# A change to a kernel

A Trainium2 kernel in Tile for eight cores. Each change is traced through the code before it is run; then its result is given, and at the end why.

## The inputs

From the reference program:

~~~python
D_MODEL = 1024
BATCH = 1
SEQ = 256
DEPTH = 2
CHUNK = 64
N_A_LAYERS = DEPTH // 2
N_B_LAYERS = DEPTH - N_A_LAYERS
A_HEADS = 8
A_HEAD_DIM = D_MODEL // A_HEADS
B_HEADS = 16
B_HEAD_DIM = D_MODEL // B_HEADS
LEFT_CHUNKS = 8
BAND = (LEFT_CHUNKS + 1) * CHUNK
REL_MIN = -(CHUNK - 1)
REL_MAX = 256
N_REL = REL_MAX - REL_MIN + 1
ATTN_SCALE = B_HEAD_DIM ** -0.5
N_GROUPS = 4
EXPERTS_PER_GROUP = 8
N_EXPERTS = N_GROUPS * EXPERTS_PER_GROUP
TOP_K = 2
D_EXPERT = 512
MOE_BLOCK = 256
D_PLE = 256
EPS = 1e-6
NEG_INF = -1e30
kernel_name = "yoco_hgrn2_chunkattn_hiermoe"
_drawn_inputs = setup_float32
def setup_float32(seed: int = 0) -> dict:
    key = jax.random.key(0)
    ks = jax.random.split(key, 24)
    f32 = jnp.float32
    D, F, E, G = D_MODEL, D_EXPERT, N_EXPERTS, N_GROUPS
    def nrm(k, shape, scale):
        return jax.random.normal(k, shape, f32) * scale
    def gain(k, shape):
        return 1.0 + 0.05 * jax.random.normal(k, shape, f32)
    return {
        "x": nrm(ks[0], (BATCH, SEQ, D), 1.0),
        "p": nrm(ks[1], (DEPTH, BATCH, SEQ, D_PLE), 1.0),
        "a_w_in": nrm(ks[2], (N_A_LAYERS, D, 4 * D), D ** -0.5),
        "a_lb_logits": nrm(ks[3], (N_A_LAYERS + 1, D), 0.1),
        "a_out_norm": gain(ks[4], (N_A_LAYERS, D)),
        "a_w_o": nrm(ks[5], (N_A_LAYERS, D, D), D ** -0.5),
        "kv_norm": gain(ks[6], (D,)),
        "w_kv": nrm(ks[7], (D, 2 * D), D ** -0.5),
        "b_w_q": nrm(ks[8], (N_B_LAYERS, D, D), D ** -0.5),
        "b_rel_bias": nrm(ks[9], (N_B_LAYERS, B_HEADS, N_REL), 0.5),
        "b_w_o": nrm(ks[10], (N_B_LAYERS, D, D), D ** -0.5),
        "norm_mix": gain(ks[11], (DEPTH, D)),
        "norm_ffn": gain(ks[12], (DEPTH, D)),
        "norm_ple": gain(ks[13], (DEPTH, D)),
        "moe_w_group": nrm(ks[14], (DEPTH, D, G), D ** -0.5),
        "moe_b_group": nrm(ks[15], (DEPTH, G), 0.01),
        "moe_w_expert": nrm(ks[16], (DEPTH, D, E), D ** -0.5),
        "moe_b_expert": nrm(ks[17], (DEPTH, E), 0.01),
        "moe_w_gate": nrm(ks[18], (DEPTH, E, D, F), D ** -0.5),
        "moe_w_up": nrm(ks[19], (DEPTH, E, D, F), D ** -0.5),
        "moe_w_down": nrm(ks[20], (DEPTH, E, F, D), F ** -0.5),
        "ple_w_proj": nrm(ks[21], (DEPTH, D_PLE, D), D_PLE ** -0.5),
        "ple_w_gate": nrm(ks[22], (DEPTH, D, D), D ** -0.5),
        "final_norm": gain(ks[23], (D,)),
    }
def setup_float32(seed=0):
    import zlib
    import numpy as np
    out = dict(_drawn_inputs(seed))
    spreads = {}
    factors = {'kv_norm': 3.638, 'norm_ple': 3.227, 'moe_b_group': 8.0, 'moe_b_expert': 5.076}
    for name, (base, spread) in spreads.items():
        noise = np.random.default_rng([zlib.crc32(name.encode()), seed]).standard_normal(out[name].shape)
        drawn = base * np.exp(spread * noise) if base else spread * noise
        out[name] = __import__('jax').numpy.asarray(drawn.astype(out[name].dtype))
    for name, factor in factors.items():
        out[name] = (out[name] * factor).astype(out[name].dtype)
    return out
def setup_inputs():
    return {k: jnp.asarray(v).astype(jnp.bfloat16) for k, v in setup_float32(0).items()}
~~~

## The kernel

This version passes the check below. Parts that the changes do not touch are left out, as marked.

~~~python
from contextlib import ExitStack
import concourse.bass as bass
from concourse import mybir
AX8 = ("core_a", "core_b", "hbm")
BF = mybir.dt.bfloat16
HF = mybir.dt.float16
FR = mybir.dt.float32r
F32 = mybir.dt.float32
ALU = mybir.AluOpType
AF = mybir.ActivationFunctionType
X = mybir.AxisListType.X
GROUPS = [list(range(8))]
EPS = 1e-6
D = 1024
WBUFS = 15
SHARE = {
    "snd": "xs", "snd1": "xs", "rcv": "xn0", "rcv1": "xn0", "oQall": "hT0", "wp1": "junk",
    "wq1": "winf", "wk1": "winq", "wv1": "winv", "wg0": "wino", "wob": "woa",
    "p0": "sig", "p0T": "lnf", "pp0": "k0", "pp1": "gc", "x2Q": "eg", "jQa": "l2", "jQb": "l2",
    "eQ": "et", "x3Q": "so", "ep0": "rso", "x2T": "xT", "x3T": "xTa", "xTb": "xT", "qkv": "S",
    "x2b": "kt", "oQ": "at", "x2QT": "sq0", "xmy": "oT0", "tp0": "v0", "oT1": "ki", "kT": "qd",
    "esm": "eb", "wn": "hid", "oall": "xb",
}
FLIGHT = 3300.0
def input_shard_spec():
    return {
        "a_lb_logits": (None, AX8),
        "a_out_norm": (None, AX8),
        "a_w_o": (None, None, AX8),
        "b_w_q": (None, None, AX8),
        "b_w_o": (None, None, AX8),
        "b_rel_bias": (None, AX8, None),
        "moe_w_gate": (None, AX8, None, None),
        "moe_w_up": (None, AX8, None, None),
        "moe_w_down": (None, AX8, None, None),
    }
class K:
    def __init__(self, tc, ins, outs, es):
        self.tc, self.nc, self.ins, self.out = tc, tc.nc, ins, outs[0]
        self.cp = es.enter_context(tc.sbuf_pool(name="cp", bufs=1))
        self.wk = es.enter_context(tc.sbuf_pool(name="wk", bufs=1))
        self.wp = es.enter_context(tc.sbuf_pool(name="wp", bufs=WBUFS))
        self.ps = es.enter_context(tc.psum_pool(name="ps", bufs=4))
        self.ps2 = es.enter_context(tc.psum_pool(name="ps2", bufs=2))
        self.bulk = []
        self.cost = []
        self.n = 0
        self.n_x = 0
        self.tab = None
    def uid(self, s):
        self.n += 1
        return f"{s}_{self.n}"
    def c(self, shape, dt, name):
        return self.cp.tile(shape, dt, name=name, tag=SHARE.get(name, name))
    def p1(self, shape, dt=F32):
        return self.ps.tile(shape, dt, name=self.uid("p1"), tag="p1")
    def p2(self, shape, dt=F32):
        return self.ps2.tile(shape, dt, name=self.uid("p2"), tag="p2")
    def w(self, shape, dt, tag):
        return self.wk.tile(shape, dt, name=self.uid(tag), tag=SHARE.get(tag, tag))
    def load(self, out, in_):
        tc = self.tc
        d = self.nc.sync.dma_start(out=out, in_=in_)
        if self.bulk:
            tc.add_manual_dep(d.ins, self.bulk[-1].ins.name, mybir.DependencyInfo(mybir.DependencyClass.NoSync, mybir.DependencyReason.DATA), reason="order")
        n = 1
        for q in out.shape:
            n *= q
        run = out.shape[-1] * 2
        cost = max(n * 2 / 330.0 * (2 if run < 512 else 1), 60.0)
        fly = cost
        for k in range(len(self.bulk) - 1, -1, -1):
            fly += self.cost[k]
            if (fly > FLIGHT and len(self.bulk) - k >= 4) or len(self.bulk) - k >= 8:
                tc.add_manual_dep(d.ins, self.bulk[k].ins.name, mybir.DependencyInfo(mybir.DependencyClass.Sync, mybir.DependencyReason.DATA), reason="flight")
                break
        self.cost.append(cost)
        self.bulk.append(d)
        return d
    def mm(self, out, lhsT, rhs, start, stop, **kw):
        return self.nc.tensor.matmul(out, lhsT, rhs, start=start, stop=stop, **kw)
    def tr(self, out, in_):
        n = in_.shape[0]
        idn = self.ident if in_.dtype == BF else self.identh
        return self.nc.tensor.transpose(out, in_, idn[0:n, 0:n])
    def act(self, out, in_, func, **kw):
        a = self.nc.scalar.activation(out, in_, func, **kw)
        if self.tab is not None:
            self.order(self.tab, a)
        return a
    def order(self, a, b):
        self.tc.add_manual_dep(b.ins, a.ins.name, mybir.DependencyInfo(mybir.DependencyClass.NoSync, mybir.DependencyReason.DATA), reason="order")
    def table(self, name, after=None):
        t = self.nc.scalar.preload_act_table_set(name)
        if after is not None:
            self.order(after, t)
        self.tab = t
    def sigm(self, out, in_, scale):
        u = self.w([128, in_.shape[-1]], F32, "sgu%d" % in_.shape[-1])
        self.act(u[:], in_, AF.Exp, scale=scale)
        self.act(u[:], u[:], AF.Ln, bias=1.0)
        self.act(out, u[:], AF.Exp, scale=-1.0)
    def rsqrt(self, out, in_, n):
        t = self.w(list(in_.shape), F32, "rsq%d" % in_.shape[-1])
        self.act(t[:], in_, AF.Ln, scale=1.0 / n, bias=self.epst[0 : in_.shape[0], :])
        self.act(out, t[:], AF.Exp, scale=-0.5)
    def gather_all(self, dst, src, pat):
        with self.tc.collective(replica_groups=GROUPS, shared_outs=[dst], sems=1) as cc:
            (r,) = cc.sems
            inc = cc.remote_dma_broadcast_einops(dst, src, remote_sem=r, repeat=pat)
            cc.wait_inc(r, inc, acquire=[dst])
    def all_to_all(self, dst, src, pat):
        with self.tc.collective(replica_groups=GROUPS, shared_outs=[dst], sems=1) as cc:
            (r,) = cc.sems
            inc = cc.remote_dma_broadcast_einops(dst, src, remote_sem=r, rearrange=pat)
            cc.wait_inc(r, inc, acquire=[dst])
    def setup(self):
        nc, ins = self.nc, self.ins
# ... lines 119 to 121 left out
        pid = self.pid_sp
# ... lines 123 to 127 left out
        def row8(ap, r0, n):
            nc.scalar.dma_start(out=rows[r0 : r0 + n, :], in_=ap)
# ... lines 130 to 137 left out
        for j, nm in ((1, "f"), (0, "q"), (2, "v"), (3, "o")):
# ... lines 139 to 145 left out
        self.wr, self.rb = [], []
# ... lines 147 to 161 left out
        g.affine_select(out=ident[:], in_=ones[:], pattern=[[-1, 128]], compare_op=ALU.is_equal, fill=0.0, base=0, channel_multiplier=1)
        identh = self.identh = c([128, 128], HF, "identh")
        nc.vector.tensor_copy(identh[:], ident[:])
        jrev = self.jrev = c([128, 128], BF, "jrev")
        g.affine_select(out=jrev[:], in_=ones[:], pattern=[[1, 128]], compare_op=ALU.is_equal, fill=0.0, base=-127, channel_multiplier=1)
        ust = self.ust = c([128, 128], BF, "ust")
        g.affine_select(out=ust[:], in_=ones[:], pattern=[[1, 128]], compare_op=ALU.is_gt, fill=0.0, base=0, channel_multiplier=-1)
# ... lines 169 to 174 left out
        io = self.iota = c([128, 32], F32, "iota")
        g.iota(io[:], pattern=[[1, 32]], base=-1000, channel_multiplier=0, allow_small_or_imprecise_dtypes=True)
        ktz = self.ktz = c([128, 4, 128], HF, "ktz")
        nc.gpsimd.memset(ktz[:], 0.0)
        qz = self.qz = c([128, 2, 256], HF, "qz")
        nc.gpsimd.memset(qz[:], 0.0)
        E = self.E = c([128, 2, 32], HF, "E")
        nc.vector.memset(E[:], 0.0)
        e16 = c([128, 16], F32, "e16")
        nc.vector.tensor_reduce(e16[:], ident[:].rearrange("p (R a) -> p a R", a=16), axis=X, op=ALU.add)
        nc.vector.tensor_copy(E[:, 0, 0:16], e16[:])
        nc.vector.tensor_copy(E[:, 1, 16:32], e16[:])
# ... lines 187 to 192 left out
        vec = self.vec = c([128, 64], F32, "vec")
        nc.vector.tensor_copy(vec[:], pr[:])
        self.gmix = [vec[:, 0:8], vec[:, 8:16]]
        self.gffn = [vec[:, 16:24], vec[:, 24:32]]
        self.gple = [vec[:, 32:40], vec[:, 40:48]]
        self.gkv = vec[:, 48:56]
        self.onorm = vec[:, 56:57]
        lb = self.lb = c([128, 4], F32, "lb")
        t = c([128, 2], F32, "lbt")
        nc.vector.tensor_sub(t[:, 0:1], vec[:, 58:59], vec[:, 57:58])
        self.act(t[:, 1:2], t[:, 0:1], AF.Exp)
        self.act(t[:, 1:2], t[:, 1:2], AF.Ln, bias=1.0)
        self.act(lb[:, 0:1], t[:, 1:2], AF.Exp, scale=-1.0)
        nc.vector.tensor_sub(lb[:, 1:2], t[:, 0:1], t[:, 1:2])
    def fold(self, w, g, n):
        self.nc.gpsimd.tensor_tensor(w.bitcast(HF), w, g.unsqueeze(2).to_broadcast([128, 8, n]), op=ALU.mult)
    def moe_loads(self, l):
        ins = self.ins
        gt, dn = [], []
        for k in range(8):
            t = self.wp.tile([128, 4, 2, 512], BF, name=f"wg{l}_{k}", tag="w")
            for j, nm in enumerate(("moe_w_gate", "moe_w_up")):
                for h in range(2):
                    self.load(t[:, 2 * h : 2 * h + 2, j, :], ins[nm][l, 2 * h : 2 * h + 2, 128 * k : 128 * (k + 1), :].rearrange("e p f -> p e f"))
            gt.append(t)
        for f in range(4):
            t = self.wp.tile([128, 4, D], BF, name=f"wd{l}_{f}", tag="w")
            for e in range(4):
                self.load(t[:, e, :], ins["moe_w_down"][l, e, 128 * f : 128 * (f + 1), :])
            dn.append(t)
        return gt, dn
    def mid_loads(self):
        nc, ins, pid = self.nc, self.ins, self.pid_sp
        pk = lambda ap: ap.rearrange("(r p) c -> p r c", p=128)
        self.p0 = self.c([128, 2, 256], BF, "p0")
        self.load(self.p0[:], ins["p"][0, 0].rearrange("(i p) k -> p i k", p=128))
        self.wp0 = self.c([128, 2, 128], BF, "wp0")
        self.load(self.wp0[:], pk(ins["ple_w_proj"][0, :, bass.ds(pid * 128, 128)]))
        self.wg0 = self.c([128, 8, 128], BF, "wg0")
        self.load(self.wg0[:], pk(ins["ple_w_gate"][0, :, bass.ds(pid * 128, 128)]))
        self.wqkv = [self.c([128, 8, 128], BF, nm) for nm in ("wq1", "wk1", "wv1")]
        self.load(self.wqkv[0][:], pk(ins["b_w_q"][0]))
        self.load(self.wqkv[1][:], pk(ins["w_kv"][:, bass.ds(pid * 128, 128)]))
        self.load(self.wqkv[2][:], pk(ins["w_kv"][:, bass.ds(pid * 128 + D, 128)]))
        self.wob = self.c([128, 8, 128], BF, "wob")
        self.load(self.wob[:], pk(ins["b_w_o"][0]))
        self.H = []
        rb = ins["b_rel_bias"][0]
        for h in range(2):
            h0 = self.c([128, 128], BF, f"h0{h}")
            h1 = self.c([128, 128], BF, f"h1{h}")
            nc.vector.memset(h0[0:64, 0:64], -1e30)
            def win(start, np_, nt):
                a = rb[h, start : start + 1]
                return bass.AP(a.tensor, a.offset, [[1, np_], [1, nt]])
            self.load(h0[64:128, :], win(0, 64, 128))
            self.load(h0[0:64, 64:128], win(0, 64, 64))
            self.load(h1[:], win(64, 128, 128))
            nc.vector.tensor_scalar(h0[:], h0[:], 8.0, None, op0=ALU.mult)
            nc.vector.tensor_scalar(h1[:], h1[:], 8.0, None, op0=ALU.mult)
            self.H.append((h0, h1))
        self.pm = self.c([32, 256], BF, "pm")
        self.load(self.pm[:], ins["p"][1, 0, bass.ds(pid * 32, 32), :])
        self.fold(self.wg0[:], self.gple[0], 128)
        self.fold(self.wqkv[0][:], self.gmix[1], 128)
        self.fold(self.wqkv[1][:], self.gkv, 128)
        self.fold(self.wqkv[2][:], self.gkv, 128)
    def mid_pre(self):
        nc = self.nc
        pt = self.p1([128, 2, 256], BF)
        for i in range(2):
            for k in range(2):
                self.tr(pt[:, k, 128 * i : 128 * (i + 1)], self.p0[:, i, 128 * k : 128 * (k + 1)])
        p0T = self.c([128, 2, 256], HF, "p0T")
        nc.vector.tensor_copy(p0T[:], pt[:])
        pp = self.p1([128, 2, 128])
        for i in range(2):
            for k in range(2):
                self.mm(pp[:, i, :], p0T[:, k, 128 * i : 128 * (i + 1)], self.wp0[:, k, :], k == 0, k == 1)
        self.pp0 = self.c([128, 2, 128], F32, "pp0")
        nc.vector.tensor_copy(self.pp0[:], pp[:])
        pmt = self.p1([128, 2, 32], BF)
        for k in range(2):
            self.tr(pmt[:, k, :], self.pm[:, 128 * k : 128 * (k + 1)])
        self.pmT = self.c([128, 2, 32], HF, "pmT")
        nc.vector.tensor_copy(self.pmT[:], pmt[:])
    def tail_loads(self):
        ins, nc = self.ins, self.nc
        self.wg1 = []
        for hf in range(2):
            t = self.wp.tile([128, 4, D], BF, name=f"wg1_{hf}", tag="w")
            for q in range(4):
                r = 4 * hf + q
                self.load(t[:, q, :], ins["ple_w_gate"][1, 128 * r : 128 * (r + 1), :])
            self.wg1.append(t)
        self.wp1 = self.c([128, 2, D], BF, "wp1")
        self.load(self.wp1[:], ins["ple_w_proj"][1].rearrange("(k p) c -> p k c", p=128))
        self.fnQ = self.c([128, 256], BF, "fnQ")
        for j in range(4):
            nc.sync.dma_start(out=self.fnQ[32 * j : 32 * (j + 1), :], in_=ins["final_norm"][256 * j : 256 * (j + 1)].partition_broadcast(32))
    def tail_pre(self):
        pp = self.p1([128, 256])
        for k in range(2):
            for j in range(4):
                self.mm(pp[32 * j : 32 * (j + 1), :], self.pmT[:, k, :], self.wp1[:, k, 256 * j : 256 * (j + 1)], k == 0, k == 1)
        self.pp1 = self.c([128, 256], F32, "pp1")
        self.nc.vector.tensor_copy(self.pp1[:], pp[:])
    def hgrn(self):
# ... lines 301 to 306 left out
        rs = c([128, 2], F32, "rs0")
        self.rsqrt(rs[:], ss[:], D)
        xn = c([128, 2, D], HF, "xn0")
        hT = c([128, 8, 256], HF, "hT0")
# ... lines 311 to 319 left out
        wf, wq, wv, wo = self.win
        def projT(w):
            p = self.p1([128, 256])
            for r in range(8):
                self.mm(p[:], w[:, r, :], hT[:, r, :], r == 0, r == 7)
            return p
        pf = projT(wf)
        pq = projT(wq)
        pv = self.p1([128, 2, 128])
# ... lines 329 to 331 left out
        po = projT(wo)
# ... lines 333 to 337 left out
        l2 = c([128, 256], F32, "l2")
        self.act(l2[:], u[:], AF.Ln, bias=1.0)
        lnf = c([128, 256], F32, "lnf")
# ... lines 341 to 349 left out
        ki = c([128, 256], FR, "ki")
        self.act(ki[:], z[:], AF.Exp, scale=-1.0, bias=self.lb[:, 1:2])
        self.act(v[:], pv[:], AF.Copy)
        qd = c([128, 256], FR, "qd")
        nc.vector.tensor_tensor(qd[:], pq[:], eg[:].rearrange("p c t -> p (c t)"), op=ALU.mult)
        kt = c([128, 256], HF, "kt")
        nc.vector.tensor_tensor(kt[:].rearrange("p (c t) -> p c t", c=4), ki[:].bitcast(F32).rearrange("p (c t) -> p c t", c=4), eg[:, :, 63:64].to_broadcast([128, 4, 64]), op=ALU.mult)
        pk = self.p1([128, 2, 128], HF)
# ... lines 358 to 363 left out
        at = c([128, 2, 128], HF, "at")
# ... lines 365 to 371 left out
        S = c([128, 3, 128], F32, "S")
# ... lines 373 to 384 left out
        so = c([128, 256], F32, "so")
# ... lines 386 to 391 left out
        rso = c([128, 256], F32, "rso")
        self.rsqrt(rso[:], pss[:], 128)
        t1 = c([128, 256], F32, "t1")
        nc.vector.scalar_tensor_tensor(t1[:], pO[:], self.onorm, so[:], op0=ALU.mult, op1=ALU.mult)
        oT = c([128, 256], HF, "oT0")
# ... lines 397 to 400 left out
        self.xT = c([128, 256], F32, "xT")
        nc.vector.tensor_copy(self.xT[:], px[:])
        return oT
    def share_x(self, xT, name):
        nc, c = self.nc, self.c
        pay = c([128, 258], HF, "pay" + name)
        nc.scalar.activation(pay[:, 0:256], xT[:], AF.Copy)
        sq = self.w([128, 256], HF, "sqs")
        nc.vector.tensor_tensor(sq[:], xT[:], xT[:], op=ALU.mult)
        pp = self.p1([128, 2])
        for i in range(2):
            self.mm(pp[:, i : i + 1], sq[:, 128 * i : 128 * (i + 1)], self.ones[:, 0:1], True, True)
        nc.vector.tensor_copy(pay[:, 256:258].bitcast(BF), pp[:])
        xall = self.wk.tile([128, 8, 258], HF, name="xall" + name, tag="xall" + "ab"[self.n_x % 2])
        self.n_x += 1
        self.gather_all(xall[:], pay[:], "R p f -> S p R f")
        ss = c([128, 2], F32, "ssx" + name)
        nc.vector.tensor_reduce(ss[:], xall[:, :, 256:258].bitcast(BF).rearrange("p r i -> p i r"), axis=X, op=ALU.add)
        rs = c([128, 2], F32, "rsx" + name)
        self.rsqrt(rs[:], ss[:], D)
        return xall, rs
    def out_proj(self, oT, wo, xT, name):
        nc, c = self.nc, self.c
        oall = self.wk.tile([128, 8, 256], HF, name="oall" + name, tag="xb")
        self.gather_all(oall[:], oT[:], "R p f -> S p R f")
        p = self.p1([128, 256])
        for r in range(8):
            self.mm(p[:], wo[:, r, :], oall[:, r, :], r == 0, r == 7)
        xn = c([128, 256], F32, "xT" + name)
        nc.vector.tensor_tensor(xn[:], p[:], xT[:], op=ALU.add)
        return xn
    def moe(self, l, xall, rs, gt, dn):
        nc, c, w = self.nc, self.c, self.w
        v = nc.vector
        pl = self.p1([128, 2, 36])
# ... lines 436 to 438 left out
        xb = self.wk.tile([128, 2, D], HF, name=f"xb{l}", tag="xb")
# ... lines 440 to 444 left out
        L = w([128, 2, 36], F32, "L")
# ... lines 446 to 459 left out
        M = w([128, 2, 32], F32, "M")
# ... lines 461 to 463 left out
        pp = self.p1([128, 2, 4])
# ... lines 465 to 469 left out
        last = self.act(ld[:], ld[:], AF.Exp)
# ... lines 471 to 475 left out
        XeT = c([128, 8, 128], HF, "XeT")
        for hf in range(2):
# ... lines 478 to 495 left out
        for i in range(2):
            self.tr(pst[:, 128 * i : 128 * (i + 1)], selg[:, i, :])
        selT = c([128, 256], HF, "selT")
        self.act(selT[:], pst[:], AF.Copy)
        pG = self.p2([128, 2, 512])
        for k in range(8):
            for j in range(2):
                for e in range(4):
                    self.mm(pG[32 * e : 32 * e + 32, j, :], XeT[:, k, 32 * e : 32 * e + 32], gt[k][:, e, j, :], k == 0, k == 7)
        eb = w([128, 512], F32, "eb")
        self.table("silu_and_others", last)
        last = self.act(eb[:], pG[:, 0, :], AF.Silu)
        self.table("natural_log_exp_and_others", last)
        hid = w([128, 512], HF, "hid")
        v.tensor_tensor(hid[:], pG[:, 1, :], eb[:], op=ALU.mult)
        ph = self.p1([128, 4, 128], HF)
        for f in range(4):
            self.tr(ph[:, f, :], hid[:, 128 * f : 128 * (f + 1)])
        hT = w([128, 4, 128], HF, "hT")
        v.tensor_copy(hT[:], ph[:])
        pY = self.p2([128, 2, 512])
        for f in range(4):
            for hf in range(2):
                for e in range(4):
                    self.mm(pY[32 * e : 32 * e + 32, hf, :], hT[:, f, 32 * e : 32 * e + 32], dn[f][:, e, 512 * hf : 512 * (hf + 1)], f == 0, f == 3)
        Y = w([128, 2, 512], HF, "Y")
        self.act(Y[:, 0, :], pY[:, 0, :], AF.Copy)
        v.tensor_copy(Y[:, 1, :], pY[:, 1, :])
        return Y, selT
    def combine0(self, Y, selT, xT):
        nc, c = self.nc, self.c
        snd = c([128, 8, 256], HF, "snd")
        Yf = Y[:].rearrange("p a b -> p (a b)")
        for q in range(4):
            p = self.p1([128, 2, 256])
            for u in range(2):
                r = 2 * q + u
                self.mm(p[:, u, :], Yf[:, 128 * r : 128 * (r + 1)], selT[:], True, True)
            if q % 2:
                self.act(snd[:, 2 * q : 2 * q + 2, :], p[:], AF.Copy)
            else:
                nc.vector.tensor_copy(snd[:, 2 * q : 2 * q + 2, :], p[:])
        rcv = c([128, 8, 256], HF, "rcv")
        self.all_to_all(rcv[:], snd[:], "R p S f -> S p R f")
        self.mid_pre()
        p = self.p1([128, 256])
        for r in range(8):
            self.mm(p[:], self.identh[:], rcv[:, r, :], r == 0, r == 7)
        x2 = c([128, 256], F32, "x2T")
        nc.vector.tensor_tensor(x2[:], p[:], xT[:], op=ALU.add)
        return x2
    def ple0(self, x2):
        nc, c = self.nc, self.c
        xall, rs = self.share_x(x2, "p0")
        pz = self.p1([128, 2, 128])
        for i in range(2):
            for r in range(8):
                self.mm(pz[:, i, :], xall[:, r, 128 * i : 128 * (i + 1)], self.wg0[:, r, :].bitcast(HF), r == 0, r == 7)
        nrs = c([128, 2], F32, "nrsp0")
        nc.vector.tensor_scalar(nrs[:], rs[:], -1.0, None, op0=ALU.mult)
        e = c([128, 2, 128], F32, "ep0")
        for i in range(2):
            self.sigm(e[:, i, :], pz[:, i, :], nrs[:, i : i + 1])
        t = c([128, 2, 128], HF, "tp0")
        nc.vector.tensor_tensor(t[:], e[:], self.pp0[:], op=ALU.mult)
        pt = self.p1([128, 256], HF)
        for i in range(2):
            self.tr(pt[:, 128 * i : 128 * (i + 1)], t[:, i, :])
        x3 = c([128, 256], F32, "x3T")
        nc.vector.tensor_tensor(x3[:], pt[:], x2[:], op=ALU.add)
        return x3
    def attn(self, xall, rs):
        nc, c = self.nc, self.c
        qkv = c([128, 2, 384], HF, "qkv")
        for i in range(2):
            p = self.p1([128, 384])
            for j in range(3):
                for r in range(8):
                    self.mm(p[:, 128 * j : 128 * (j + 1)], xall[:, r, 128 * i : 128 * (i + 1)], self.wqkv[j][:, r, :].bitcast(HF), r == 0, r == 7)
            self.act(qkv[:, i, :], p[:], AF.Copy, scale=rs[:, i : i + 1])
        pt = self.p1([128, 2, 256], HF)
        for j in range(2):
            for i in range(2):
                self.tr(pt[:, j, 128 * i : 128 * (i + 1)], qkv[:, i, 128 * j : 128 * (j + 1)])
        kT = c([128, 256], HF, "kT")
        for h in range(2):
            sl = slice(64 * h, 64 * h + 64)
            nc.vector.tensor_copy(self.qz[sl, h, :], pt[sl, 0, :])
        self.act(kT[:], pt[:, 1, :], AF.Copy)
        wT = c([128, 2, 3, 128], HF, "wT")
        pw = self.p1([128, 2, 3, 128], HF)
        for i in range(2):
            nk = 128 * (i + 1)
            p = self.p1([128, 2, nk])
            for h in range(2):
                self.mm(p[:, h, :], self.qz[:, h, 128 * i : 128 * (i + 1)], kT[:, 0:nk], True, False)
                for sb in range(i + 1):
                    self.mm(p[:, h, 128 * sb : 128 * (sb + 1)], self.H[h][i - sb][:], self.jrev[:], False, sb == i)
            mx = self.w([128, 2], F32, "mx")
            nc.vector.tensor_reduce(mx[:], p[:], axis=X, op=ALU.max)
            nc.vector.tensor_scalar(mx[:], mx[:], -0.125, None, op0=ALU.mult)
            sm = self.w([128, 2], F32, "sm")
            e = self.w([128, 2, 256], F32, "esm")
            for h in range(2):
                self.act(e[:, h, 0:nk], p[:, h, :], AF.Exp, scale=0.125, bias=mx[:, h : h + 1], accum_out=sm[:, h : h + 1])
            nc.vector.reciprocal(sm[:], sm[:])
            wn = self.w([128, 2, 256], HF, "wn")
            for h in range(2):
                nc.vector.tensor_scalar(wn[:, h, 0:nk], e[:, h, 0:nk], sm[:, h : h + 1], None, op0=ALU.mult)
                for sb in range(i + 1):
                    self.tr(pw[:, h, i + sb, :], wn[:, h, 128 * sb : 128 * (sb + 1)])
            nc.vector.tensor_copy(wT[:, :, i : 2 * i + 1, :], pw[:, :, i : 2 * i + 1, :])
        po = self.p1([128, 256])
        for h in range(2):
            for i in range(2):
                for sb in range(i + 1):
                    self.mm(po[64 * h : 64 * h + 64, 128 * i : 128 * (i + 1)], qkv[:, sb, 256 + 64 * h : 256 + 64 * h + 64], wT[:, h, i + sb, :], sb == 0, sb == i)
        oT = c([128, 256], HF, "oT1")
        nc.vector.tensor_copy(oT[:], po[:])
        return oT
    def tail(self, Y, selT, xall):
        nc, c = self.nc, self.c
# ... lines 618 to 628 left out
        xmy = c([128, 8, 32], HF, "xmy")
# ... lines 630 to 640 left out
        x2 = c([128, 256], F32, "x2Q")
        v.tensor_copy(x2[:], px[:])
        def rstd(x, nm):
            s = c([128, 1], F32, "sQ" + nm)
            jk = c([128, 256], F32, "jQ" + nm)
            self.act(jk[:], x, AF.Square, accum_out=s[:])
            p = self.p1([128, 1])
            self.mm(p[:], self.j4[:].rearrange("p j t -> p (j t)"), s[:], True, True)
            r = c([128, 1], F32, "rQ" + nm)
            self.rsqrt(r[:], p[:], D)
            return r
        x2b = c([128, 256], HF, "x2b")
        v.tensor_copy(x2b[:], px[:])
        rs = rstd(x2[:], "a")
        pt = self.p1([128, 2, 128], HF)
        xT = c([128, 2, 4, 32], HF, "x2QT")
        gp = self.gple[1].rearrange("p (j h) -> p h j", h=2)
        for h in range(2):
            self.tr(pt[:, h, :], x2b[:, 128 * h : 128 * (h + 1)])
        v.tensor_tensor(xT[:].rearrange("p h j t -> p (h j) t"), pt[:].rearrange("p h (j t) -> p (h j) t", j=4), self.gpl1[:].unsqueeze(2).to_broadcast([128, 8, 32]), op=ALU.mult)
        pz = self.p1([128, 256])
        for r in range(8):
            for j in range(4):
                self.mm(pz[32 * j : 32 * j + 32, :], xT[:, r % 2, r // 2, :], self.wg1[r // 4][:, r % 4, 256 * j : 256 * j + 256], r == 0, r == 7)
        nrs = c([128, 1], F32, "nrQ")
        v.tensor_scalar(nrs[:], rs[:], -1.0, None, op0=ALU.mult)
        e = c([128, 256], F32, "eQ")
        self.sigm(e[:], pz[:], nrs[:])
        v.tensor_tensor(e[:], e[:], self.pp1[:], op=ALU.mult)
        x3 = c([128, 256], F32, "x3Q")
# ... lines 671 to 674 left out
        oall = c([128, 8, 256], BF, "oQall")
        self.gather_all(oall[:], o[:], "R p f -> S p R f")
        dst = self.out[0].rearrange("(r t) (j f) -> j t r f", r=8, j=4)
        for j in range(4):
            eng = (nc.sync, nc.scalar)[j % 2]
            eng.dma_start(out=dst[j], in_=oall[32 * j : 32 * j + 32, :, :])
    def run(self):
        nc, c = self.nc, self.c
        self.setup()
        gt0, dn0 = self.moe_loads(0)
        for l in range(2):
            nc.vector.tensor_tensor(self.wr[l][:].bitcast(HF), self.wr[l][:], self.gffn[l].unsqueeze(2).to_broadcast([128, 8, 36]), op=ALU.mult)
        self.gpl1 = c([128, 8], F32, "gpl1")
        nc.vector.tensor_copy(self.gpl1[:].rearrange("p (h j) -> p h j", h=2), self.gple[1].rearrange("p (j h) -> p h j", h=2))
        oT = self.hgrn()
        xT = self.out_proj(oT, self.woa, self.xT, "a")
        xall, rs = self.share_x(xT, "m0")
        Y, selT = self.moe(0, xall, rs, gt0, dn0)
        self.mid_loads()
        gt1, dn1 = self.moe_loads(1)
        x2 = self.combine0(Y, selT, xT)
        x3 = self.ple0(x2)
        xall, rs = self.share_x(x3, "a1")
        oT = self.attn(xall, rs)
        xT = self.out_proj(oT, self.wob, x3, "b")
        xall, rs = self.share_x(xT, "m1")
        self.tail_loads()
        Y, selT = self.moe(1, xall, rs, gt1, dn1)
        self.tail(Y, selT, xall)
def kernel(tc, ins, outs):
    with ExitStack() as es:
        K(tc, ins, outs, es).run()
~~~

## The check

Each version is built for the chip and then run in the instruction-level simulator with its race detector on. The run must end, and the outputs must be finite and agree with the reference within bounds. A version can fail by a data race, a semaphore race, a deadlock, NaN or inf, wrong values, a read of memory that it has not written, or a refusal by the build. The simulator fills memory that was never written with NaN and refuses most reads of bytes that still belong to an earlier tile. Tile gives a tile its slot at its first write; tiles of one tag take their slots in the order in which the code first writes them, while other ready work may be reordered; a deadlock over slots is found when the kernel is built.

## Change 1, to the kernel above

~~~diff
--- before.py
+++ after.py
@@ -12,14 +12,14 @@
 GROUPS = [list(range(8))]
 EPS = 1e-6
 D = 1024
-WBUFS = 15
+WBUFS = 30
 SHARE = {
     "snd": "xs", "snd1": "xs", "rcv": "xn0", "rcv1": "xn0", "oQall": "hT0", "wp1": "junk",
     "wq1": "winf", "wk1": "winq", "wv1": "winv", "wg0": "wino", "wob": "woa",
     "p0": "sig", "p0T": "lnf", "pp0": "k0", "pp1": "gc", "x2Q": "eg", "jQa": "l2", "jQb": "l2",
-    "eQ": "et", "x3Q": "so", "ep0": "rso", "x2T": "xT", "x3T": "xTa", "xTb": "xT", "qkv": "S",
-    "x2b": "kt", "oQ": "at", "x2QT": "sq0", "xmy": "oT0", "tp0": "v0", "oT1": "ki", "kT": "qd",
-    "esm": "eb", "wn": "hid", "oall": "xb",
+    "eQ": "lnf", "ep0": "so", "x3Q": "rso", "x2T": "xT", "x3T": "xTa", "xTb": "xT", "bias": "S", "sc": "eb", "wn": "hid",
+    "x2b": "l2", "x2QT": "sq0", "xmy": "oT0", "tp0": "v0", "oT1": "ki", "kT": "qd", "qT": "rso", "vv": "at", "oQ": "kt",
+    "oall": "xb",
 }
 FLIGHT = 3300.0
 def input_shard_spec():
@@ -162,6 +162,8 @@
         g.affine_select(out=ident[:], in_=ones[:], pattern=[[-1, 128]], compare_op=ALU.is_equal, fill=0.0, base=0, channel_multiplier=1)
         identh = self.identh = c([128, 128], HF, "identh")
         nc.vector.tensor_copy(identh[:], ident[:])
+        onesh = self.onesh = c([128, 128], HF, "onesh")
+        nc.vector.memset(onesh[:], 1.0)
         jrev = self.jrev = c([128, 128], BF, "jrev")
         g.affine_select(out=jrev[:], in_=ones[:], pattern=[[1, 128]], compare_op=ALU.is_equal, fill=0.0, base=-127, channel_multiplier=1)
         ust = self.ust = c([128, 128], BF, "ust")
@@ -176,8 +178,10 @@
         g.iota(io[:], pattern=[[1, 32]], base=-1000, channel_multiplier=0, allow_small_or_imprecise_dtypes=True)
         ktz = self.ktz = c([128, 4, 128], HF, "ktz")
         nc.gpsimd.memset(ktz[:], 0.0)
-        qz = self.qz = c([128, 2, 256], HF, "qz")
-        nc.gpsimd.memset(qz[:], 0.0)
+        self.H = []
+        for h in range(2):
+            self.H.append((c([128, 128], BF, f"h0{h}"), c([128, 128], BF, f"h1{h}")))
+            nc.vector.memset(self.H[h][0][0:64, 0:64], -1e30)
         E = self.E = c([128, 2, 32], HF, "E")
         nc.vector.memset(E[:], 0.0)
         e16 = c([128, 16], F32, "e16")
@@ -196,6 +200,8 @@
         self.gffn = [vec[:, 16:24], vec[:, 24:32]]
         self.gple = [vec[:, 32:40], vec[:, 40:48]]
         self.gkv = vec[:, 48:56]
+        self.gq = c([128, 8], F32, "gq")
+        nc.vector.tensor_scalar(self.gq[:], vec[:, 8:16], 0.125, None, op0=ALU.mult)
         self.onorm = vec[:, 56:57]
         lb = self.lb = c([128, 4], F32, "lb")
         t = c([128, 2], F32, "lbt")
@@ -208,85 +214,89 @@
         self.nc.gpsimd.tensor_tensor(w.bitcast(HF), w, g.unsqueeze(2).to_broadcast([128, 8, n]), op=ALU.mult)
     def moe_loads(self, l):
         ins = self.ins
-        gt, dn = [], []
-        for k in range(8):
-            t = self.wp.tile([128, 4, 2, 512], BF, name=f"wg{l}_{k}", tag="w")
-            for j, nm in enumerate(("moe_w_gate", "moe_w_up")):
+        g, u, d = [], [], []
+        for dst, nm in ((g, "moe_w_gate"), (u, "moe_w_up")):
+            for k in range(8):
+                t = self.wp.tile([128, 4, 512], BF, name=f"{nm}{l}_{k}", tag="w")
                 for h in range(2):
-                    self.load(t[:, 2 * h : 2 * h + 2, j, :], ins[nm][l, 2 * h : 2 * h + 2, 128 * k : 128 * (k + 1), :].rearrange("e p f -> p e f"))
-            gt.append(t)
-        for f in range(4):
-            t = self.wp.tile([128, 4, D], BF, name=f"wd{l}_{f}", tag="w")
-            for e in range(4):
-                self.load(t[:, e, :], ins["moe_w_down"][l, e, 128 * f : 128 * (f + 1), :])
-            dn.append(t)
-        return gt, dn
+                    self.load(t[:, 2 * h : 2 * h + 2, :], ins[nm][l, 2 * h : 2 * h + 2, 128 * k : 128 * (k + 1), :].rearrange("e p f -> p e f"))
+                dst.append(t)
+        for hf in range(2):
+            for f in range(4):
+                t = self.wp.tile([128, 4, 512], BF, name=f"wd{l}_{hf}_{f}", tag="w")
+                for h in range(2):
+                    self.load(t[:, 2 * h : 2 * h + 2, :], ins["moe_w_down"][l, 2 * h : 2 * h + 2, 128 * f : 128 * (f + 1), 512 * hf : 512 * (hf + 1)].rearrange("e p f -> p e f"))
+                d.append(t)
+        return g, u, d
     def mid_loads(self):
         nc, ins, pid = self.nc, self.ins, self.pid_sp
         pk = lambda ap: ap.rearrange("(r p) c -> p r c", p=128)
+        self.wg0 = self.c([128, 8, 128], BF, "wg0")
+        self.load(self.wg0[:], pk(ins["ple_w_gate"][0, :, bass.ds(pid * 128, 128)]))
         self.p0 = self.c([128, 2, 256], BF, "p0")
         self.load(self.p0[:], ins["p"][0, 0].rearrange("(i p) k -> p i k", p=128))
         self.wp0 = self.c([128, 2, 128], BF, "wp0")
         self.load(self.wp0[:], pk(ins["ple_w_proj"][0, :, bass.ds(pid * 128, 128)]))
-        self.wg0 = self.c([128, 8, 128], BF, "wg0")
-        self.load(self.wg0[:], pk(ins["ple_w_gate"][0, :, bass.ds(pid * 128, 128)]))
         self.wqkv = [self.c([128, 8, 128], BF, nm) for nm in ("wq1", "wk1", "wv1")]
         self.load(self.wqkv[0][:], pk(ins["b_w_q"][0]))
         self.load(self.wqkv[1][:], pk(ins["w_kv"][:, bass.ds(pid * 128, 128)]))
         self.load(self.wqkv[2][:], pk(ins["w_kv"][:, bass.ds(pid * 128 + D, 128)]))
-        self.wob = self.c([128, 8, 128], BF, "wob")
-        self.load(self.wob[:], pk(ins["b_w_o"][0]))
-        self.H = []
         rb = ins["b_rel_bias"][0]
         for h in range(2):
-            h0 = self.c([128, 128], BF, f"h0{h}")
-            h1 = self.c([128, 128], BF, f"h1{h}")
-            nc.vector.memset(h0[0:64, 0:64], -1e30)
             def win(start, np_, nt):
                 a = rb[h, start : start + 1]
                 return bass.AP(a.tensor, a.offset, [[1, np_], [1, nt]])
+            h0, h1 = self.H[h]
             self.load(h0[64:128, :], win(0, 64, 128))
             self.load(h0[0:64, 64:128], win(0, 64, 64))
             self.load(h1[:], win(64, 128, 128))
-            nc.vector.tensor_scalar(h0[:], h0[:], 8.0, None, op0=ALU.mult)
-            nc.vector.tensor_scalar(h1[:], h1[:], 8.0, None, op0=ALU.mult)
-            self.H.append((h0, h1))
+        self.wob = self.c([128, 8, 128], BF, "wob")
+        self.load(self.wob[:], pk(ins["b_w_o"][0]))
         self.pm = self.c([32, 256], BF, "pm")
         self.load(self.pm[:], ins["p"][1, 0, bass.ds(pid * 32, 32), :])
+    def mid_pre0(self):
+        nc = self.nc
         self.fold(self.wg0[:], self.gple[0], 128)
-        self.fold(self.wqkv[0][:], self.gmix[1], 128)
+        pt = self.p1([128, 2, 256], BF)
+        for i in range(2):
+            for k in range(2):
+                self.tr(pt[:, k, 128 * i : 128 * (i + 1)], self.p0[:, i, 128 * k : 128 * (k + 1)])
+        p0T = self.c([128, 2, 256], BF, "p0T")
+        nc.vector.tensor_copy(p0T[:], pt[:])
+        pp = self.p1([128, 256])
+        for k in range(2):
+            self.mm(pp[:], self.wp0[:, k, :], p0T[:, k, :], k == 0, k == 1)
+        self.pp0 = self.c([128, 256], F32, "pp0")
+        self.act(self.pp0[:], pp[:], AF.Copy)
+        self.fold(self.wqkv[0][:], self.gq, 128)
+    def mid_pre1(self):
+        nc = self.nc
         self.fold(self.wqkv[1][:], self.gkv, 128)
         self.fold(self.wqkv[2][:], self.gkv, 128)
-    def mid_pre(self):
-        nc = self.nc
-        pt = self.p1([128, 2, 256], BF)
-        for i in range(2):
-            for k in range(2):
-                self.tr(pt[:, k, 128 * i : 128 * (i + 1)], self.p0[:, i, 128 * k : 128 * (k + 1)])
-        p0T = self.c([128, 2, 256], HF, "p0T")
-        nc.vector.tensor_copy(p0T[:], pt[:])
-        pp = self.p1([128, 2, 128])
-        for i in range(2):
-            for k in range(2):
-                self.mm(pp[:, i, :], p0T[:, k, 128 * i : 128 * (i + 1)], self.wp0[:, k, :], k == 0, k == 1)
-        self.pp0 = self.c([128, 2, 128], F32, "pp0")
-        nc.vector.tensor_copy(self.pp0[:], pp[:])
+        self.bias = self.c([128, 2, 3, 128], BF, "bias")
+        for h in range(2):
+            pb = self.p1([128, 3, 128])
+            for blk, j in ((0, 0), (1, 1), (2, 0)):
+                self.mm(pb[:, blk, :], self.H[h][j][:], self.jrev[:], True, True)
+            if h:
+                self.act(self.bias[:, h], pb[:], AF.Copy)
+            else:
+                nc.vector.tensor_copy(self.bias[:, h], pb[:])
         pmt = self.p1([128, 2, 32], BF)
         for k in range(2):
             self.tr(pmt[:, k, :], self.pm[:, 128 * k : 128 * (k + 1)])
-        self.pmT = self.c([128, 2, 32], HF, "pmT")
+        self.pmT = self.c([128, 2, 32], BF, "pmT")
         nc.vector.tensor_copy(self.pmT[:], pmt[:])
     def tail_loads(self):
         ins, nc = self.ins, self.nc
         self.wg1 = []
-        for hf in range(2):
-            t = self.wp.tile([128, 4, D], BF, name=f"wg1_{hf}", tag="w")
-            for q in range(4):
-                r = 4 * hf + q
-                self.load(t[:, q, :], ins["ple_w_gate"][1, 128 * r : 128 * (r + 1), :])
+        for qr in range(4):
+            t = self.wp.tile([128, 2, D], BF, name=f"wg1_{qr}", tag="w")
+            self.load(t[:], ins["ple_w_gate"][1, 256 * qr : 256 * (qr + 1), :].rearrange("(q p) c -> p q c", p=128))
             self.wg1.append(t)
         self.wp1 = self.c([128, 2, D], BF, "wp1")
-        self.load(self.wp1[:], ins["ple_w_proj"][1].rearrange("(k p) c -> p k c", p=128))
+        for k in range(2):
+            self.load(self.wp1[:, k, :], ins["ple_w_proj"][1, 128 * k : 128 * (k + 1), :])
         self.fnQ = self.c([128, 256], BF, "fnQ")
         for j in range(4):
             nc.sync.dma_start(out=self.fnQ[32 * j : 32 * (j + 1), :], in_=ins["final_norm"][256 * j : 256 * (j + 1)].partition_broadcast(32))
@@ -419,6 +429,16 @@
         rs = c([128, 2], F32, "rsx" + name)
         self.rsqrt(rs[:], ss[:], D)
         return xall, rs
+    def spread(self, rs, name):
+        v = self.nc.vector
+        dg = self.w([128, 2, 128], HF, "dg")
+        for i in range(2):
+            v.tensor_scalar(dg[:, i, :], self.identh[:], rs[:, i : i + 1], None, op0=ALU.mult)
+        p = self.p1([128, 256])
+        self.mm(p[:], self.onesh[:], dg[:].rearrange("p i t -> p (i t)"), True, True)
+        rb = self.w([128, 256], F32, "rsb")
+        self.act(rb[:], p[:], AF.Copy)
+        return rb
     def out_proj(self, oT, wo, xT, name):
         nc, c = self.nc, self.c
         oall = self.wk.tile([128, 8, 256], HF, name="oall" + name, tag="xb")
@@ -429,7 +449,7 @@
         xn = c([128, 256], F32, "xT" + name)
         nc.vector.tensor_tensor(xn[:], p[:], xT[:], op=ALU.add)
         return xn
-    def moe(self, l, xall, rs, gt, dn):
+    def moe(self, l, xall, rs, wts):
         nc, c, w = self.nc, self.c, self.w
         v = nc.vector
         pl = self.p1([128, 2, 36])
@@ -497,30 +517,35 @@
             self.tr(pst[:, 128 * i : 128 * (i + 1)], selg[:, i, :])
         selT = c([128, 256], HF, "selT")
         self.act(selT[:], pst[:], AF.Copy)
-        pG = self.p2([128, 2, 512])
-        for k in range(8):
-            for j in range(2):
+        gw, uw, dw = wts
+        pG = self.p1([128, 512])
+        pU = self.p1([128, 512])
+        for pX, wx in ((pG, gw), (pU, uw)):
+            for k in range(8):
                 for e in range(4):
-                    self.mm(pG[32 * e : 32 * e + 32, j, :], XeT[:, k, 32 * e : 32 * e + 32], gt[k][:, e, j, :], k == 0, k == 7)
+                    self.mm(pX[32 * e : 32 * e + 32, :], XeT[:, k, 32 * e : 32 * e + 32], wx[k][:, e, :], k == 0, k == 7)
         eb = w([128, 512], F32, "eb")
         self.table("silu_and_others", last)
-        last = self.act(eb[:], pG[:, 0, :], AF.Silu)
+        last = self.act(eb[:], pG[:], AF.Silu)
         self.table("natural_log_exp_and_others", last)
         hid = w([128, 512], HF, "hid")
-        v.tensor_tensor(hid[:], pG[:, 1, :], eb[:], op=ALU.mult)
+        v.tensor_tensor(hid[:], pU[:], eb[:], op=ALU.mult)
         ph = self.p1([128, 4, 128], HF)
         for f in range(4):
             self.tr(ph[:, f, :], hid[:, 128 * f : 128 * (f + 1)])
         hT = w([128, 4, 128], HF, "hT")
         v.tensor_copy(hT[:], ph[:])
-        pY = self.p2([128, 2, 512])
-        for f in range(4):
-            for hf in range(2):
+        Y = w([128, 2, 512], HF, "Y")
+        for hf in range(2):
+            pY = self.p1([128, 512])
+            for f in range(4):
                 for e in range(4):
-                    self.mm(pY[32 * e : 32 * e + 32, hf, :], hT[:, f, 32 * e : 32 * e + 32], dn[f][:, e, 512 * hf : 512 * (hf + 1)], f == 0, f == 3)
-        Y = w([128, 2, 512], HF, "Y")
-        self.act(Y[:, 0, :], pY[:, 0, :], AF.Copy)
-        v.tensor_copy(Y[:, 1, :], pY[:, 1, :])
+                    self.mm(pY[32 * e : 32 * e + 32, :], hT[:, f, 32 * e : 32 * e + 32], dw[4 * hf + f][:, e, :], f == 0, f == 3)
+            if hf:
+                self.act(Y[:, 1, 0:256], pY[:, 0:256], AF.Copy)
+                v.tensor_copy(Y[:, 1, 256:512], pY[:, 256:512])
+            else:
+                self.act(Y[:, 0, :], pY[:], AF.Copy)
         return Y, selT
     def combine0(self, Y, selT, xT):
         nc, c = self.nc, self.c
@@ -537,7 +562,7 @@
                 nc.vector.tensor_copy(snd[:, 2 * q : 2 * q + 2, :], p[:])
         rcv = c([128, 8, 256], HF, "rcv")
         self.all_to_all(rcv[:], snd[:], "R p S f -> S p R f")
-        self.mid_pre()
+        self.mid_pre0()
         p = self.p1([128, 256])
         for r in range(8):
             self.mm(p[:], self.identh[:], rcv[:, r, :], r == 0, r == 7)
@@ -547,71 +572,72 @@
     def ple0(self, x2):
         nc, c = self.nc, self.c
         xall, rs = self.share_x(x2, "p0")
-        pz = self.p1([128, 2, 128])
-        for i in range(2):
-            for r in range(8):
-                self.mm(pz[:, i, :], xall[:, r, 128 * i : 128 * (i + 1)], self.wg0[:, r, :].bitcast(HF), r == 0, r == 7)
-        nrs = c([128, 2], F32, "nrsp0")
-        nc.vector.tensor_scalar(nrs[:], rs[:], -1.0, None, op0=ALU.mult)
-        e = c([128, 2, 128], F32, "ep0")
-        for i in range(2):
-            self.sigm(e[:, i, :], pz[:, i, :], nrs[:, i : i + 1])
-        t = c([128, 2, 128], HF, "tp0")
-        nc.vector.tensor_tensor(t[:], e[:], self.pp0[:], op=ALU.mult)
-        pt = self.p1([128, 256], HF)
-        for i in range(2):
-            self.tr(pt[:, 128 * i : 128 * (i + 1)], t[:, i, :])
+        self.mid_pre1()
+        pz = self.p1([128, 256])
+        for r in range(8):
+            self.mm(pz[:], self.wg0[:, r, :].bitcast(HF), xall[:, r, 0:256], r == 0, r == 7)
+        rb = self.spread(rs, "p0")
+        e = c([128, 256], F32, "ep0")
+        nc.vector.tensor_tensor(e[:], pz[:], rb[:], op=ALU.mult)
+        self.sigm(e[:], e[:], -1.0)
+        nc.vector.tensor_tensor(e[:], e[:], self.pp0[:], op=ALU.mult)
         x3 = c([128, 256], F32, "x3T")
-        nc.vector.tensor_tensor(x3[:], pt[:], x2[:], op=ALU.add)
+        nc.vector.tensor_tensor(x3[:], e[:], x2[:], op=ALU.add)
         return x3
     def attn(self, xall, rs):
         nc, c = self.nc, self.c
-        qkv = c([128, 2, 384], HF, "qkv")
-        for i in range(2):
-            p = self.p1([128, 384])
-            for j in range(3):
-                for r in range(8):
-                    self.mm(p[:, 128 * j : 128 * (j + 1)], xall[:, r, 128 * i : 128 * (i + 1)], self.wqkv[j][:, r, :].bitcast(HF), r == 0, r == 7)
-            self.act(qkv[:, i, :], p[:], AF.Copy, scale=rs[:, i : i + 1])
-        pt = self.p1([128, 2, 256], HF)
-        for j in range(2):
-            for i in range(2):
-                self.tr(pt[:, j, 128 * i : 128 * (i + 1)], qkv[:, i, 128 * j : 128 * (j + 1)])
-        kT = c([128, 256], HF, "kT")
-        for h in range(2):
-            sl = slice(64 * h, 64 * h + 64)
-            nc.vector.tensor_copy(self.qz[sl, h, :], pt[sl, 0, :])
-        self.act(kT[:], pt[:, 1, :], AF.Copy)
+        v = nc.vector
+        wq, wk, wv = self.wqkv
+        rb = None
+        qk = []
+        for w, nm in ((wk, "kT"), (wq, "qT")):
+            p = self.p1([128, 256])
+            for r in range(8):
+                self.mm(p[:], w[:, r, :].bitcast(HF), xall[:, r, 0:256], r == 0, r == 7)
+            if rb is None:
+                rb = self.spread(rs, "a1")
+            t = c([128, 256], HF, nm)
+            v.tensor_tensor(t[:], p[:], rb[:], op=ALU.mult)
+            qk.append(t)
+        kT, qT = qk
+        ps = self.p2([128, 2, 512])
+        for i in range(2):
+            for h in range(2):
+                sl = slice(64 * h, 64 * h + 64)
+                self.mm(ps[:, h, 128 * i : 128 * i + 128 * (i + 1)], qT[sl, 128 * i : 128 * (i + 1)], kT[sl, 0 : 128 * (i + 1)], True, True)
+        pv = self.p1([128, 2, 128])
+        vv = c([128, 2, 128], HF, "vv")
+        for i in range(2):
+            for r in range(8):
+                self.mm(pv[:, i, :], xall[:, r, 128 * i : 128 * (i + 1)], wv[:, r, :].bitcast(HF), r == 0, r == 7)
+        for i in range(2):
+            self.act(vv[:, i, :], pv[:, i, :], AF.Copy, scale=rs[:, i : i + 1])
+        bias = self.bias[:].rearrange("p h b t -> p h (b t)")
+        sc = self.w([128, 2, 384], F32, "sc")
+        mx = self.w([128, 2, 2], F32, "mx")
+        sm = self.w([128, 2, 2], F32, "sm")
+        wn = self.w([128, 2, 384], HF, "wn")
         wT = c([128, 2, 3, 128], HF, "wT")
-        pw = self.p1([128, 2, 3, 128], HF)
-        for i in range(2):
-            nk = 128 * (i + 1)
-            p = self.p1([128, 2, nk])
+        po = self.p1([128, 256])
+        oT = c([128, 256], HF, "oT1")
+        for i in range(2):
+            cs = slice(128 * i, 128 * i + 128 * (i + 1))
+            v.tensor_tensor(sc[:, :, cs], ps[:, :, cs], bias[:, :, cs], op=ALU.add)
+            v.tensor_reduce(mx[:, i, :], sc[:, :, cs], axis=X, op=ALU.max)
+            v.tensor_scalar(mx[:, i, :], mx[:, i, :], -1.0, None, op0=ALU.mult)
             for h in range(2):
-                self.mm(p[:, h, :], self.qz[:, h, 128 * i : 128 * (i + 1)], kT[:, 0:nk], True, False)
+                self.act(sc[:, h, cs], sc[:, h, cs], AF.Exp, bias=mx[:, i, h : h + 1], accum_out=sm[:, i, h : h + 1])
+            v.reciprocal(sm[:, i, :], sm[:, i, :])
+            pw = self.p1([128, 2, i + 1, 128], HF)
+            for h in range(2):
+                v.tensor_scalar(wn[:, h, cs], sc[:, h, cs], sm[:, i, h : h + 1], None, op0=ALU.mult)
                 for sb in range(i + 1):
-                    self.mm(p[:, h, 128 * sb : 128 * (sb + 1)], self.H[h][i - sb][:], self.jrev[:], False, sb == i)
-            mx = self.w([128, 2], F32, "mx")
-            nc.vector.tensor_reduce(mx[:], p[:], axis=X, op=ALU.max)
-            nc.vector.tensor_scalar(mx[:], mx[:], -0.125, None, op0=ALU.mult)
-            sm = self.w([128, 2], F32, "sm")
-            e = self.w([128, 2, 256], F32, "esm")
+                    self.tr(pw[:, h, sb, :], wn[:, h, 128 * (i + sb) : 128 * (i + sb + 1)])
+            v.tensor_copy(wT[:, :, i : 2 * i + 1, :], pw[:])
             for h in range(2):
-                self.act(e[:, h, 0:nk], p[:, h, :], AF.Exp, scale=0.125, bias=mx[:, h : h + 1], accum_out=sm[:, h : h + 1])
-            nc.vector.reciprocal(sm[:], sm[:])
-            wn = self.w([128, 2, 256], HF, "wn")
-            for h in range(2):
-                nc.vector.tensor_scalar(wn[:, h, 0:nk], e[:, h, 0:nk], sm[:, h : h + 1], None, op0=ALU.mult)
                 for sb in range(i + 1):
-                    self.tr(pw[:, h, i + sb, :], wn[:, h, 128 * sb : 128 * (sb + 1)])
-            nc.vector.tensor_copy(wT[:, :, i : 2 * i + 1, :], pw[:, :, i : 2 * i + 1, :])
-        po = self.p1([128, 256])
-        for h in range(2):
-            for i in range(2):
-                for sb in range(i + 1):
-                    self.mm(po[64 * h : 64 * h + 64, 128 * i : 128 * (i + 1)], qkv[:, sb, 256 + 64 * h : 256 + 64 * h + 64], wT[:, h, i + sb, :], sb == 0, sb == i)
-        oT = c([128, 256], HF, "oT1")
-        nc.vector.tensor_copy(oT[:], po[:])
+                    self.mm(po[64 * h : 64 * h + 64, 128 * i : 128 * (i + 1)], vv[:, sb, 64 * h : 64 * h + 64], wT[:, h, i + sb, :], sb == 0, sb == i)
+            self.act(oT[:, 128 * i : 128 * (i + 1)], po[:, 128 * i : 128 * (i + 1)], AF.Copy)
         return oT
     def tail(self, Y, selT, xall):
         nc, c = self.nc, self.c
@@ -661,7 +687,7 @@
         pz = self.p1([128, 256])
         for r in range(8):
             for j in range(4):
-                self.mm(pz[32 * j : 32 * j + 32, :], xT[:, r % 2, r // 2, :], self.wg1[r // 4][:, r % 4, 256 * j : 256 * j + 256], r == 0, r == 7)
+                self.mm(pz[32 * j : 32 * j + 32, :], xT[:, r % 2, r // 2, :], self.wg1[r // 2][:, r % 2, 256 * j : 256 * j + 256], r == 0, r == 7)
         nrs = c([128, 1], F32, "nrQ")
         v.tensor_scalar(nrs[:], rs[:], -1.0, None, op0=ALU.mult)
         e = c([128, 256], F32, "eQ")
@@ -681,7 +707,7 @@
     def run(self):
         nc, c = self.nc, self.c
         self.setup()
-        gt0, dn0 = self.moe_loads(0)
+        w0 = self.moe_loads(0)
         for l in range(2):
             nc.vector.tensor_tensor(self.wr[l][:].bitcast(HF), self.wr[l][:], self.gffn[l].unsqueeze(2).to_broadcast([128, 8, 36]), op=ALU.mult)
         self.gpl1 = c([128, 8], F32, "gpl1")
@@ -689,9 +715,9 @@
         oT = self.hgrn()
         xT = self.out_proj(oT, self.woa, self.xT, "a")
         xall, rs = self.share_x(xT, "m0")
-        Y, selT = self.moe(0, xall, rs, gt0, dn0)
+        Y, selT = self.moe(0, xall, rs, w0)
         self.mid_loads()
-        gt1, dn1 = self.moe_loads(1)
+        w1 = self.moe_loads(1)
         x2 = self.combine0(Y, selT, xT)
         x3 = self.ple0(x2)
         xall, rs = self.share_x(x3, "a1")
@@ -699,7 +725,7 @@
         xT = self.out_proj(oT, self.wob, x3, "b")
         xall, rs = self.share_x(xT, "m1")
         self.tail_loads()
-        Y, selT = self.moe(1, xall, rs, gt1, dn1)
+        Y, selT = self.moe(1, xall, rs, w1)
         self.tail(Y, selT, xall)
 def kernel(tc, ins, outs):
     with ExitStack() as es:
~~~

### Trace

1. Hunks in order.
 - Header: `WBUFS` goes 15 to 30; `SHARE` moves `eQ`, `ep0`, `x3Q`, `x2b`, `oQ` and adds `bias`, `sc`, `qT`, `vv`.
 - `setup`: adds `onesh` and `gq`, drops `qz`, and creates the four `H` tiles with their memset.
 - `moe_loads`: 24 tiles of [128,4,512] in tag `w`.
 - `mid_loads`: load order changes and the scalings by 8 go. `mid_pre` splits into `mid_pre0` and `mid_pre1`, with `bias` made there.
 - `tail_loads`: four `wg1` tiles [128,2,D]; `wp1` in two loads.
 - `spread`: new, with `dg`, a `p1` bank and `rsb`.
 - `moe`: `pG`, `pU`, `pY` are single `p1` banks.
 - `ple0`: transposed product. `attn`: rewritten with `ps` in `p2`, and `sc`, `wn`, `po`, `pw`.
 - `tail`: `wg1` index becomes `r // 2`, `r % 2`. `run`: tuple plumbing.

2. Is the weight ring larger or short? The old tile was 4·2·512·2 = 8192 bytes or 4·1024·2 = 8192; 15 of them make 122,880. The new tile is 4·512·2 = 4096, as is 2·1024·2; 30 make 122,880. The total is unchanged. Layer 0 takes 24 slots, so the first 6 tiles of layer 1 fit at once and the other 18 take slots of layer 0, freed by `moe(0)`. The four `wg1` tiles are the 49th to 52nd and need the 19th to 22nd freed, which are also layer 0 tiles (`wd0_0_2` to `wd0_1_1`), read in `moe(0)`. No cycle arises there.

3. Are the weight indices right? `dst` is `g` then `u`, each indexed by k from 0 to 7. `d` is appended with hf outer and f inner, so `dw[4 * hf + f]` reads (0,0) at 0, (1,0) at 4 and (1,3) at 7. `wg1`: tile qr holds rows 256·qr + 128·q; r = 5 gives tile 2, q = 1, row 640 = 128·5. These agree.

4. `moe` PSUM: [128,512] F32 is 2048 bytes, one bank. Expert e writes partitions 32e to 32e+31, a separate quadrant, so `start` clears only that expert's bits, as the Trainium skill's PSUM page states for bank × quadrant. `hid` takes one PSUM input (`pU`) and one SBUF input (`eb`). Closed.

5. `H` in `setup`: the memset covers rows 0:64, columns 0:64; the loads cover 64:128 and 0:64 × 64:128. Every byte of `h0` is written before `mid_pre1` multiplies it by `jrev`, both BF. The factors 8 and 0.125 vanish together: `gq` is `vec[:, 8:16]` (the `gmix[1]` slice) times 0.125, folded into wq, so q·k/8 plus the unscaled bias matches the old (q·k + 8·bias)/8. `p0T` and `pmT` are now BF beside BF `wp0` and `wp1`. Closed.

6. `ple0`: `pz` = wg0ᵀ·xall is [channel, token], and `pp0` = wp0ᵀ·p0T has the same layout. The scale must vary along the free axis: `dg` is diag(rs), and the ones-by-`dg` product puts rs[t] in every row at column 128·i + t. `sigm` with scale -1.0 reads `e`, writes `u`, and writes `e` only in its last call. `x3` adds two SBUF operands. Closed.

7. `attn` scores: `qT[sl]` and `kT[sl]` share start partition 0 or 64. Head h writes `ps[:, h, ...]`, and 512 F32 is exactly one bank, so the two row tiles hit different banks; that avoids the row-tile collision warned of on the PSUM page. Columns: i = 0 gives 0:128, i = 1 gives 128:384. `cs` matches, and bias blocks (0,0), (1,1), (2,0) are the diagonal, the previous block and the diagonal.

8. `attn` tiles: in `p1` the first writes run K product, `spread`, Q product, `pv`, `pw` for i = 0, `po`, `pw` for i = 1. Each earlier tile has its reader before any slot it blocks is needed; only `po` stays live across `pw`, with three more slots. `po` for i = 1 clears bits in its bank, but the i = 0 sums are complete and their data stay. `sc` of 3072 bytes shares `eb`, and `wn` of 1536 shares `hid`; the tags grow to the larger size, a small growth. `vv` is 512 bytes in `at`, `bias` 1536 in `S` (3·128·4 = 1536). Closed.

9. The remaining aliases, in `cp` with `bufs=1`. `eQ` in `lnf` follows `p0T`, whose readers are in `mid_pre0`. `ep0` in `so` and `qT` then `x3Q` in `rso` follow finished users. `x2b` now has tag `l2`, and so has `jQa`. Are the two live together?

10. The printed `tail` gives the order:
 - `v.tensor_copy(x2b[:], px[:])` writes `x2b` first, taking the only `l2` slot;
 - `rs = rstd(x2[:], "a")` then runs `self.act(jk[:], x, AF.Square, accum_out=s[:])`, where `jk` is `jQa`, again `l2`;
 - only later does `self.tr(pt[:, h, :], x2b[:, 128 * h : 128 * (h + 1)])` read `x2b`, for h = 0 and 1.
 So the first write of `jQa` waits until both transposes have read `x2b`. In the old table `x2b` was in `kt`, away from `l2`.

11. Could the scheduler move the transposes ahead, since they depend only on `x2b` and `identh`? Their output `pt` is a `p1` tile. Between `px` and `pt`, `rstd` writes its own `p1` tile `p` by `self.mm(p[:], ..., s[:], True, True)`. Tiles of one tag are first written in code order, so `pt` may not be written before `p`. The product for `p` reads `s`, which is the `accum_out` of the Square that writes `jQa`.

12. The cycle is: `jQa` waits for the release of `x2b`; that release waits for the transposes into `pt`; `pt` waits behind `p`; `p` waits for `s`; `s` comes from the instruction that writes `jQa`. Free banks among the four of `p1` do not break it, because the constraint is first-write order. No left-out line lies between these statements.

13. Partly left out are the other users of `l2`, `kt`, `lnf` and `rso` in `hgrn`, and lines 671 to 674 of `tail`; none of them can release `x2b` before its printed readers.

14. Weighing: weight ring, PSUM banks, layouts and scales close. The `l2` alias of `x2b` and `jQa` forms a slot cycle on every schedule that keeps the stated order, and it is met when the kernel is built, before any value is computed. The forecast is a deadlock over slots.

Verdict before the run: it deadlocks (chance of passing: 4 in 100).

### Result

The version deadlocked.

~~~text
concourse.bass_interp.DeadlockException: Deadlock detected!
Tile jQa_1342 (needed by I-1343, InstActivation from kernel.py::87) is waiting for a slot of tag 'l2' of pool 'cp' (bufs=1); all of that tag's slots are held by x2b_1339.
If the tiles on a line above must be live at the same time, raise bufs= for their tag or give some of them another tag.
Core 0, ins I-1345, InstMatmult from kernel.py::81 deadlocked waiting for instruction I-1343, InstActivation from kernel.py::87 to complete in instruction I-1345
Core 0, ins I-1348, InstActivation from kernel.py::87 deadlocked waiting for instruction I-1345, InstMatmult from kernel.py::81 to complete in instruction I-1348
Core 0, ins I-1349, InstActivation from kernel.py::87 deadlocked waiting for instruction I-1348, InstActivation from kernel.py::87 to complete in instruction I-1349
Core 0, ins I-1352, InstMatmult from kernel.py::85 deadlocked waiting for instruction I-1345, InstMatmult from kernel.py::81 to start in instruction I-1352
Core 0, ins I-1353, InstMatmult from kernel.py::85 deadlocked waiting for instruction I-1352, InstMatmult from kernel.py::85 to start in instruction I-1353
Core 0, ins I-1353, InstMatmult from kernel.py::85 deadlocked waiting for instruction I-1345, InstMatmult from kernel.py::81 to start in instruction I-1353
Core 0, ins I-1354, InstTensorTensor from kernel.py::686 deadlocked waiting for instruction I-1352, InstMatmult from kernel.py::85 to complete in instruction I-1354
Core 0, ins I-1354, InstTensorTensor from kernel.py::686 deadlocked waiting for instruction I-1353, InstMatmult from kernel.py::85 to complete in instruction I-1354
Core 0, ins I-1354, InstTensorTensor from kernel.py::686 deadlocked waiting for instruction I-1345, InstMatmult from kernel.py::81 to start in instruction I-1354
Core 0, ins I-1356, InstMatmult from kernel.py::81 deadlocked waiting for instruction I-1354, InstTen
~~~

## Trying a fix

Step 12 of the trace found it. The message's I-1343 is the Square that writes `jQa_1342` and waits for tag `l2`, held by `x2b_1339`; I-1345 is the matmul that needs its `accum_out`, and the transposes I-1352 and I-1353 wait for I-1345 to start. Giving `x2b` the tag `at` frees `jQa`.

~~~diff
--- before.py
+++ after.py
@@ -19,5 +19,5 @@
     "p0": "sig", "p0T": "lnf", "pp0": "k0", "pp1": "gc", "x2Q": "eg", "jQa": "l2", "jQb": "l2",
     "eQ": "lnf", "ep0": "so", "x3Q": "rso", "x2T": "xT", "x3T": "xTa", "xTb": "xT", "bias": "S", "sc": "eb", "wn": "hid",
-    "x2b": "l2", "x2QT": "sq0", "xmy": "oT0", "tp0": "v0", "oT1": "ki", "kT": "qd", "qT": "rso", "vv": "at", "oQ": "kt",
+    "x2b": "at", "x2QT": "sq0", "xmy": "oT0", "tp0": "v0", "oT1": "ki", "kT": "qd", "qT": "rso", "vv": "at", "oQ": "kt",
     "oall": "xb",
 }
~~~

Tag `at` then serves `at`, `vv` and `x2b` in turn, each 512 bytes, so it does not grow. The last printed reader of `vv` is in `attn`, long before `tail`, and `oQ` stays in `kt`. `jQa` and `jQb` follow the finished `l2` tile. What remains is what the deadlock hid: the numerics of the rewritten attention. The counts in the trace close, so passing is likely. Chance of passing: 87 in 100.

The patched version passed the check.

The pass confirms that moving `x2b` to `at` removes the cycle, and that the rewritten attention, which the deadlock had hidden, holds in the simulator; the patched version was not run on a chip. The patch cures the fault and gives up only the placing of `x2b` in `l2`. The write of `x2b` now follows the last use of `vv`. Its data should need that anyway, since `tail` starts from tensors made after `attn`, though the lines that make `px` are left out. That `l2` of `hgrn` is finished by then rested partly on left-out lines.

## Why change 1 failed

The rule that decides is the check's statement that tiles of one tag are first written in code order. It orders `jQa` behind `x2b` in `l2`, whose one slot makes `jQa` wait for the last reader of `x2b`, and `pt` behind `p` in `p1`, where free banks do not help. Before the change `"x2b": "kt"` kept `x2b` out of the tag of `jQa`, so the Square could run before the transposes.

On a chip. The build stops while the instructions are being ordered, so no program exists and nothing reaches a chip.

The trace in hindsight. Steps 10 to 12 decided it: the single `l2` slot, then the order of `p` before `pt`, then the closed cycle. The message and the passing run bear them out. The recounts hold: 30·4096 = 15·8192 = 122,880 bytes, tiles 49 to 52 take the slots of 19 to 22, and `sc` is 3072 bytes. Steps 9 and 13 partly concern unprinted uses in `hgrn` and `tail`, but the cycle needs none of them. The build's stop left the values of the failing version untested; the patched version, which differs in one tag, settles the doubts about weight ring, layouts and scales for the simulator.

To carry over. When a change moves a tile to another shared tag, list that tag's tiles in the order of their first writes. Check that no tile's last reader must wait, through data or first-write order in another tag, for the first write of the tile that takes its slot.
